# A change to a kernel

A Trainium2 kernel in raw Bass. Each change is traced through the code before it is run; then its result is given, and at the end why.

## The inputs

From the reference program:

~~~python
D_MODEL = 1024
BATCH = 1
SEQ = 256
DEPTH = 2
HEAD_DIM = 64
EPS = 1e-6
N_BRANCH = 3
CONV_WIDTH = D_MODEL
CONV_KERNEL = 31
RET_HEADS = 4
RET_QK_DIM = D_MODEL // RET_HEADS
RET_V_DIM = 2 * RET_QK_DIM
RET_CHUNK = 128
RET_THETA = 10000.0
ATTN_HEADS = D_MODEL // HEAD_DIM
ATTN_KV_HEADS = 4
ATTN_WINDOW = 128
ATTN_BLOCK = 128
ROPE_THETA = 500000.0
ROPE_DIM = HEAD_DIM // 4
IN_SPLITS = (
    2 * CONV_WIDTH,
    CONV_WIDTH,
    RET_HEADS * RET_QK_DIM,
    RET_HEADS * RET_QK_DIM,
    RET_HEADS * RET_V_DIM,
    RET_HEADS * RET_V_DIM,
    ATTN_HEADS * HEAD_DIM,
    ATTN_KV_HEADS * HEAD_DIM,
    ATTN_KV_HEADS * HEAD_DIM,
    ATTN_HEADS * HEAD_DIM,
    N_BRANCH * D_MODEL,
)
IN_WIDTH = sum(IN_SPLITS)
D_MIX = D_MODEL
N_Q_HEADS = 8
N_KV_HEADS = 2
GQA_GROUP = N_Q_HEADS // N_KV_HEADS
D_ATTN = N_Q_HEADS * HEAD_DIM
D_KV = N_KV_HEADS * HEAD_DIM
WINDOW = 128
ATT_BLOCK = 128
N_BUCKETS = 32
MAX_DISTANCE = 128
D_CONV = D_MIX // 4
CONV_WIDTH_2 = 3
def setup_inputs(seed=0):
    out = dict(first_inputs(seed))
    for name, value in second_inputs(seed + 1).items():
        if name != "x":
            out[name + "_2"] = value
    return out
def setup_inputs(seed=0):
    import zlib
    import numpy as np
    out = dict(_drawn_inputs(seed))
    spreads = {}
    factors = {'conv_b': 4.766,
     'conv_ln_g': 7.603,
     'conv_ln_b': 8.0,
     'q_norm_g': 8.0,
     'k_norm_g': 8.0,
     'attn_sink': 8.0,
     'norm1_g_2': 6.029,
     'norm2_g_2': 8.0,
     'q_norm_g_2': 8.0,
     'k_norm_g_2': 8.0,
     'attn_sink_2': 22.073,
     'sgu_b_2': 8.0,
     'out_norm_g_2': 6.944}
    for name, (base, spread) in spreads.items():
        noise = np.random.default_rng([zlib.crc32(name.encode()), seed]).standard_normal(out[name].shape)
        drawn = base * np.exp(spread * noise) if base else spread * noise
        out[name] = __import__('jax').numpy.asarray(drawn.astype(out[name].dtype))
    for name, factor in factors.items():
        out[name] = (out[name] * factor).astype(out[name].dtype)
    return out
~~~

## The kernel

This version passes the check below. Parts that the changes do not touch are left out, as marked.

~~~python
import numpy as np
from contextlib import ExitStack
import concourse.bass as bass
from concourse import mybir
F32 = mybir.dt.float32
F32R = mybir.dt.float32r
U32 = mybir.dt.uint32
ACT = mybir.ActivationFunctionType
ALU = mybir.AluOpType
AX = mybir.AxisListType
P = 128
DEPTH = 2
D = 1024
KT = D // P
T = 256
NT = T // P
EPS = 1e-6
TAPS = 31
PADC = TAPS // 2
UNIT = 2048
CH = 512
NEG = -1e30
GLU_A, GLU_B, CGATE, RQ, RK, RV, RG, AQ, AK, AV, AG, GL = (
    0, 1024, 2048, 3072, 4096, 5120, 7168, 9216, 10240, 10496, 10752, 11776)
class Plan:
    def __init__(self):
        self.steps, self.units, self.slots = [], 0, 0
    def add(self, name, kind, j=0, units=0, slots=0):
        self.steps.append(dict(name=name, kind=kind, j=j, u=self.units, nu=units, n=self.slots, ns=slots))
        self.units += units
        self.slots += slots
def plan_first():
    pl, src = Plan(), []
    def half_units(w, c0, rows=(0,)):
        for r0 in rows:
            for h in (0, 1):
                src.append((w, r0 + h * 512, c0, "A"))
    def wide_unit(w, c0):
        src.append((w, 0, c0, "B"))
    for j in range(4):
        wide_unit("w_in", GLU_B + 256 * j)
        pl.add("glu_b", "B", j, 1, 1)
        wide_unit("w_in", GLU_A + 256 * j)
        pl.add("glu_a", "B", j, 1, 1)
    for j in range(4):
        wide_unit("w_in", CGATE + 256 * j)
        pl.add("cgate", "B", j, 1, 1)
    half_units("w_in", AQ)
    pl.add("aq", "A", 0, 2, 2)
    half_units("w_in", AQ + CH)
    pl.add("aq", "A", 1, 2, 2)
    pl.add("tq", "T", 0)
    half_units("w_in", AK)
    pl.add("akv", "A", 0, 2, 2)
    pl.add("tq", "T", 1)
    half_units("w_in", AG)
    pl.add("agate", "A", 0, 2, 2)
    pl.add("tk", "T", 0)
    half_units("w_in", AG + CH)
    pl.add("agate", "A", 1, 2, 2)
    for h in range(4):
        wide_unit("w_in", RQ + 256 * h)
        pl.add("rq", "B", h, 1, 1)
        if h == 3:
            pl.add("conv_mean", "T")
        wide_unit("w_in", RK + 256 * h)
        pl.add("rk", "B", h, 1, 1)
    pl.add("conv_centre", "T")
    half_units("w_in", GL)
    pl.add("g0", "A", 0, 2, 2)
    pl.add("conv_var", "T")
    pl.add("conv_scale", "T")
    half_units("w_in", GL + CH)
    pl.add("g0", "A", 1, 2, 2)
    pl.add("attn_start", "T")
    half_units("w_conv_out", 0)
    pl.add("out0", "A", 0, 2, 2)
    between = ([("w_conv_out", CH, "out0", 1)] + [("w_in", RV + CH * c, "rv", c) for c in range(4)] +
               [("w_in", GL + 2048 + CH * c, "g2", c) for c in range(2)])
    for pair in range(8):
        pl.add("attn_probs", "T", pair)
        if pair < len(between):
            w, c0, name, c = between[pair]
            half_units(w, c0)
            pl.add(name, "A", c, 2, 2)
        pl.add("attn_values", "T", pair, slots=1)
    pl.add("attn_act", "T")
    for c in range(2):
        half_units("w_attn_out", CH * c)
        pl.add("out2", "A", c, 2, 2)
    pl.add("decays", "T")
    def rgate(c):
        half_units("w_in", RG + CH * c)
        pl.add("rgate", "A", c, 2, 2)
    rgate(0)
    pl.add("ret_scores", "T", 0)
    rgate(1)
    pl.add("ret_values", "T", 0, slots=2)
    pl.add("ret_scores", "T", 1)
    rgate(2)
    pl.add("ret_out", "T", 0)
    pl.add("ret_values", "T", 1, slots=2)
    pl.add("ret_scores", "T", 2)
    rgate(3)
    pl.add("ret_out", "T", 1)
    pl.add("ret_values", "T", 2, slots=2)
    pl.add("ret_scores", "T", 3)
    for c in range(2):
        half_units("w_in", GL + 1024 + CH * c)
        pl.add("g1", "A", c, 2, 2)
    pl.add("ret_out", "T", 2)
    pl.add("ret_values", "T", 3, slots=2)
    pl.add("ret_out", "T", 3)
    for c in range(2):
        half_units("w_ret_out", CH * c, (0, 1024))
        pl.add("out1", "A", c, 4, 2)
    pl.add("merge_act", "T")
    for c in range(2):
        half_units("w_out", CH * c)
        pl.add("final", "A", c, 2, 2)
    assert len(src) == pl.units
    return pl, src
PLAN1, SRC1 = plan_first()
U1 = PLAN1.units
class Steps:
    def __init__(self, engine, sem):
        self.engine, self.sem, self.n = engine, sem, 0
    def step(self, ins):
        ins.then_inc(self.sem, 1)
        self.n += 1
        return self.n
    def wait(self, n=None):
        self.engine.wait_ge(self.sem, self.n if n is None else n)
    def link(self, ins):
        self.step(ins)
        self.wait()
def arena(nc, base):
    at = [base]
    def place(name, shape, dtype=F32, offset=None):
        size = 4
        for s in shape[1:]:
            size *= s
        if offset is None:
# ... lines 144 to 166 left out
def first_layer(nc, env, l, inp):
# ... lines 168 to 218 left out
    with ExitStack() as cx:
        psA = cx.enter_context(nc.psum_tensor("f_psA", [P, 4, CH], F32))
        psS = cx.enter_context(nc.psum_tensor("f_psS", [P, 4, CH], F32))
        names = """in_x in_par in_bg raw0 raw1 hi_ready lo_ready unit_done acc_read small_ready small_read
            dve_step pool_step const_ready par_ready x_sq x_rstd x_norm h_hi_ready tanh_ready g_t
            a_sq a_ss a_rstd a_qn act_hi act_lo conv_y conv_sq conv_sd conv_u conv_t conv_p
            s_ready s_masked s_negmax s_exp s_sink pt_ready pt_read o_ready m_add
            decay_exp dec_arg dec_ready ro_ready r_var r_rstd r_og m_done x_done out_x""".split()
        S = {n: cx.enter_context(nc.semaphore("f_" + n)) for n in names}
# ... lines 228 to 233 left out
        by = {(s["name"], s["j"]): s for s in steps}
        small, m = {}, 0
        for name, count in (("norm", 4), ("tq0", 2), ("tq1", 2), ("tk", 2), ("conv", 2)):
# ... lines 237 to 248 left out
        def bias_of(branch):
            return inp["bgate"][bass.ds(l * 3 + branch, 1), :, :].rearrange("o p n -> p (o n)")
        with nc.Block() as block:
            @block.sync
            def _(sp):
                sp.dma_start(Xr[:, :, :], x_dram).then_inc(S["in_x"], 16)
                sp.dma_start(CO[:, :], inp["consts"][:, 0:n1]).then_inc(S["in_par"], 16)
                sp.dma_start(PA[:, :], inp["par1"][bass.ds(l, 1), :, :].rearrange("o p n -> p (o n)")).then_inc(S["in_par"], 16)
                def load(u, k):
                    src = inp["ws1"][bass.ds(l * U1 + u, 1), :, :].rearrange("o p n -> p (o n)")
# ... lines 259 to 266 left out
                sp.wait_ge(env["out_ada"], l * (16 * ADA_U) + 16 * ADA_U)
# ... lines 268 to 272 left out
            def _(pe):
                ident = con["ident"]
                pe.wait_ge(S["in_par"], 32)
# ... lines 276 to 290 left out
                pe.wait_ge(S["x_norm"], 2)
                transposes(small["norm"], tmpx)
                pe.wait_ge(S["small_read"], small["norm"] + 4)
                for s in steps:
# ... lines 295 to 333 left out
                    elif name == "tq":
                        for b in range(2):
                            bank = small_bank(small[f"tq{j}"] + b)
                            pe.wait_ge(S["a_qn"], NT * (j + 1))
# ... lines 338 to 343 left out
                    elif name == "tk":
                        for b in range(2):
                            bank = small_bank(small["tk"] + b)
                            pe.wait_ge(S["a_qn"], NT * 3)
# ... lines 348 to 436 left out
            def _(act):
# ... lines 438 to 457 left out
                for t in range(NT):
                    nc.scalar.activation(tg[:, t, :], Xr[:, t, :], ACT.Square, accum_out=SS[:, t:t + 1]).then_inc(S["x_sq"], 1)
                act.wait_ge(S["in_par"], 32)
                nc.scalar.activation(par["decay"], par["decay"], ACT.Exp).then_inc(S["decay_exp"], 1)
                heads(2)
                for kt in range(KT):
                    act.wait_ge(S["small_ready"], small["norm"] + kt // 2 + 1)
                    nc.scalar.activation(h_hi[:, kt, :], psS[:, (small["norm"] + kt // 2) % 4, (kt % 2) * T:(kt % 2 + 1) * T],
                                         ACT.Copy, scale=par["norm_g"][:, kt:kt + 1]).then_inc(S["h_hi_ready"], 1)
                asq = 0
                for s in steps:
# ... lines 469 to 480 left out
                    elif name in ("aq", "akv"):
                        w = CH if name == "aq" else 256
                        for t in range(NT):
                            if asq >= 4:
                                act.wait_ge(S["a_ss"], asq - 3)
                            nc.scalar.activation(tg[:, (asq % 4) // 2, (asq % 2) * CH:(asq % 2) * CH + w], psA[:, (n + t) % 4, 0:w],
                                                 ACT.Square).then_inc(S["a_sq"], 1)
# ... lines 488 to 505 left out
                    elif name in ("tq", "tk"):
                        m = small[f"tq{j}" if name == "tq" else "tk"]
                        dst = qT if name == "tq" else kT
                        for b in range(2):
                            act.wait_ge(S["small_read"], m + b)
                            act.wait_ge(S["small_ready"], m + b + 1)
                            k = (4 * j if name == "tq" else 0) + 2 * b
# ... lines 513 to 556 left out
            def _(pool):
                own = Steps(pool, S["pool_step"])
# ... lines 559 to 562 left out
                nc.gpsimd.memset(ones[:, :], 1.0 / D).then_inc(S["const_ready"], 1)
                nc.gpsimd.memset(vpad[:, :, 0:PADC], 0.0).then_inc(S["const_ready"], 1)
                nc.gpsimd.memset(vpad[:, :, PADC + T:VW], 0.0).then_inc(S["const_ready"], 1)
                own.wait()
                pool.wait_ge(S["x_sq"], NT)
                rstd(RS, SS, NT, 1.0 / D, S["x_rstd"])
                pool.wait_ge(S["x_norm"], NT)
                def modulation(u):
                    place = inp["ada"][bass.ds(l * ADA_U + u, 1), :, :].rearrange("o p n -> p (o n)")
                    if u:
                        pool.wait_ge(env["out_ada"], l * (16 * ADA_U) + u * 16)
                    pool.dma_start(ada, place).then_inc(env["in_ada"], 16)
                    pool.wait_ge(env["in_ada"], l * (16 * ADA_U) + (u * 16 + 16))
# ... lines 576 to 580 left out
                    parts = inp["mod_parts"][bass.ds(l * ADA_U + u, 1), :, :].rearrange("o p n -> p (o n)")
                    pool.dma_start(parts, ada[:, 0:256]).then_inc(env["out_ada"], 16)
                for u in range(6):
                    modulation(u)
                for i in range(6):
                    pool.wait_ge(S["a_ss"], i + 1)
                    w = 8 if i < 4 else 4
                    rstd(ARS[:, 8 * i:8 * i + w], ASS[:, 8 * i:8 * i + w], w, 1.0 / 64, S["a_rstd"])
                for u in range(6, ADA_U - 4):
# ... lines 590 to 593 left out
                for u in range(ADA_U - 4, ADA_U):
                    modulation(u)
            @block.vector
            def _(dve):
                own = Steps(dve, S["dve_step"])
# ... lines 599 to 615 left out
                dve.wait_ge(S["in_par"], 32)
# ... lines 617 to 621 left out
                dve.wait_ge(S["x_rstd"], 1)
                dve.wait_ge(S["in_x"], 16)
                for t in range(NT):
                    V.tensor_scalar(tmpx[:, t, :], Xr[:, t, :], RS[:, t:t + 1], None, ALU.mult).then_inc(S["x_norm"], 1)
                rests(2)
                for kt in range(KT):
                    dve.wait_ge(S["h_hi_ready"], kt - kt % 2 + 2)
# ... lines 629 to 634 left out
                def taps(upto):
                    for i in range(tap_next[0], min(upto, taps_total)):
# ... lines 637 to 641 left out
                        if k == 0:
                            if f == 0:
                                dve.wait_ge(S["const_ready"], 3)
# ... lines 645 to 668 left out
                for s in steps:
# ... lines 670 to 690 left out
                    elif name in ("aq", "akv"):
                        nh = 8 if name == "aq" else 4
                        for t in range(NT):
                            dve.wait_ge(S["a_sq"], asq + 1)
                            sq = tg[:, (asq % 4) // 2, (asq % 2) * CH:(asq % 2) * CH + nh * 64].rearrange("p (h n) -> p h n", n=64)
                            V.tensor_reduce(ASS[:, 8 * asq:8 * asq + nh], sq, AX.X, ALU.add).then_inc(S["a_ss"], 1)
                            asq += 1
                        for t in range(NT):
# ... lines 699 to 706 left out
                            dve.wait_ge(S["a_rstd"], i + 1)
# ... lines 708 to 712 left out
                            if nh == 8:
                                ins.then_inc(S["a_qn"], 1)
                            else:
                                own.link(ins)
                                V.tensor_copy(kx[:, :, 1, :], x).then_inc(S["a_qn"], 1)
                    elif name in ("rq", "rk"):
# ... lines 719 to 728 left out
                        if (name, j) == ("rq", 0):
                            dve.wait_ge(S["small_ready"], small["tk"] + 2)
# ... lines 731 to 872 left out
BIAS_N = 384
def plan_second():
    pl, src = Plan(), []
# ... lines 876 to 903 left out
ADA_U = 24
def prepare(nc, env, inp):
# ... lines 906 to 912 left out
    with ExitStack() as cx:
        psb = cx.enter_context(nc.psum_tensor("p_psb", [P, H2, CH], F32))
        names = "in_c in_rel x_copied c_tanh_ready c_sum c_ready neg_row bias_mm bias_rows bias_out".split()
        S = {n: cx.enter_context(nc.semaphore("p_" + n)) for n in names}
        with nc.Block() as block:
            @block.sync
            def _(sp):
                sp.dma_start(rel[0:32, :], inp["rel"]).then_inc(S["in_rel"], 16)
                sp.dma_start(pick[0:33, :], inp["pick"]).then_inc(S["in_rel"], 16)
                sp.dma_start(x_dram, inp["x"]).then_inc(S["x_copied"], 16)
                sp.wait_ge(S["x_copied"], 16)
            @block.scalar
            def _(act):
                act.dma_start(c_in[:, :], inp["c"]).then_inc(S["in_c"], 16)
# ... lines 927 to 939 left out
                    last = nc.tensor.matmul(psb[:, h, 0:BIAS_N], rel[0:33, h:h + 1].to_broadcast([33, P]), pick[0:33, :], start=True, stop=True)
                last.then_inc(S["bias_mm"], 1)
            @block.vector
            def _(dve):
                V = nc.vector
                dve.wait_ge(S["in_c"], 16)
                dve.wait_ge(S["c_tanh_ready"], 1)
                V.scalar_tensor_tensor(c_act[:, :], c_tanh[:, :], 1.0, c_in[:, :], ALU.add, ALU.mult).then_inc(S["c_sum"], 1)
                dve.wait_ge(S["c_sum"], 1)
                V.tensor_scalar(c_act[:, :], c_act[:, :], 0.5, None, ALU.mult).then_inc(S["c_ready"], 1)
                dve.wait_ge(S["bias_mm"], 1)
                V.tensor_copy(rows[:, :, :], psb[:, :, 0:BIAS_N]).then_inc(S["bias_rows"], 1)
        clear(nc, S)
def second_mixer(nc, env, l, inp):
    x_dram = env["xd"]
    pb = arena(nc, env["base"])
    h_hi, h_lo = env["h_hi"], env["h_lo"]
    Xr = pb("s_x", [P, NT, D])
    ident = pb("s_ident", [P, P])
    iota = pb("s_iota", [P, P])
    caus = pb("s_caus", [P, P])
    PA = pb("s_par", [P, P2N])
    par = {k: PA[:, a:a + n] for k, (a, n) in P2OFF.items()}
    mod = env["mod"]
    SH1, SC1, G1, SH2, SC2 = (mod[:, 8 * i:8 * i + 8] for i in range(5))
    bt = pb("s_bias", [P, H2, T])
    sgw = pb("s_sgw", [P, 4, P])
    keys = pb("s_keys", [P, 16, NE])
    NRAW, NW = 2, 3
    raw = pb("s_raw", [P, NRAW, UNIT])
    w_hi = pb("s_whi", [P, NW, UNIT], F32R)
    w_lo = pb("s_wlo", [P, NW, UNIT], F32R)
    mix_at = pb.at[0]
    a_hi = pb("s_ahi", [P, KT, T], F32R)
    a_lo = pb("s_alo", [P, KT, T], F32R)
    tmp = pb("s_tmp", [P, 4, CH])
    stat = pb("s_stat", [P, 192])
    minus_half = pb("s_mhalf", [P, 8])
    ones = pb("s_ones", [P, P])
    rt = pb("s_rt", [P, T])
    g1 = pb("s_g1", [P, D])
    late_at = pb.at[0]
    parts = pb("s_parts", [P, ADA_U, 256], offset=late_at)
    qn = pb("s_qn", [P, NT, CH])
    kd = pb("s_kd", [P, NT, 256])
    qT = pb("s_qT", [P, 4, T])
    kT = pb("s_kT", [P, 2, T])
    av = pb("s_av", [P, NT, P])
    su = pb("s_su", [P, NT, 256])
    sv = pb("s_sv", [P, NT, 256])
    ya = pb("s_ya", [P, NT, CH])
    ys = pb("s_ys", [P, NT, 256])
    ch = pb("s_ch", [P, 2, T])
    zp = pb("s_zp", [P, 2, T + 2])
    cy = pb("s_cy", [P, 2, T])
    sm = pb("s_sm", [P, 2, 768])
    pt = pb("s_pt", [P, 2, 384])
    top = pb.at[0]
    pb.at[0] = late_at
    qp = pb("s_qp", [P, 2, 2 * T])
    sc = pb("s_sc", [P, 2, 4, NE])
    sc2 = pb("s_sc2", [P, 2, 4, NE])
    tv = pb("s_tv", [P, 2, NT, 8, 16])
    ti = pb("s_ti", [P, 2, NT, 8, 16], U32)
    tf = pb("s_tf", [P, 2, NT, 8, 16])
    cand = pb("s_cand", [P, 2, NT, 256])
    cand2 = pb("s_cand2", [P, 2, NT, 256])
    bv = pb("s_bv", [P, NT, 8, 16])
    bp = pb("s_bp", [P, NT, 8, 16], U32)
    bx = pb("s_bx", [P, 2, NT, 8, 16], U32)
    bf = pb("s_bf", [P, 2, NT, 8, 16])
    iv = pb("s_iv", [P, 3, NT, 128])
    assert max(top, pb.at[0]) <= nc.sbuf_usable_end, (top, pb.at[0], nc.sbuf_usable_end)
    tmpx = tmp[:, :, :].rearrange("p (t a) n -> p t (a n)", t=NT)
    hots = tmp[:, :, :].rearrange("p (b a) (c s n) -> p b (a c) s n", b=2, c=2, n=16)
    SS, RS, ASS, ARS, NMX, SUM, ES, RDEN, NSINK, GS1, GS2, GSS, GRS, YSS, YRS, SS2, RS2, ESUM = (
        stat[:, a:b] for a, b in ((0, 2), (2, 4), (4, 28), (28, 52), (52, 68), (68, 84), (84, 100), (100, 116),
                                  (116, 124), (124, 132), (132, 140), (140, 148), (148, 156), (156, 160), (160, 164),
                                  (164, 166), (166, 168), (168, 184)))
    with ExitStack() as cx:
        psA = cx.enter_context(nc.psum_tensor("s_psA", [P, 4, CH], F32))
        psS = cx.enter_context(nc.psum_tensor("s_psS", [P, 4, CH], F32))
        names = """in_x in_par in_bias raw0 raw1 hi_ready lo_ready unit_done acc_read small_ready small_read
            dve_step pool_step const_ready in_parts mod_mm mod_here x_sq x_rstd x_norm h_hi_ready h_lo_ready a_sq a_ss a_rstd a_qn
            s_ready s_masked s_negmax s_exp s_sink pt_ready pt_read o_ready y_attn y_sq y_rstd
            g_sq g_ss g_rstd g_vn g_mm c_sq c_sd c_n a_hi_ready y_n w_masked g1_mm
            q_copied t_sub t_exp iv_ready x_done out_x g1_ready
            hot_ready numbered chosen""".split()
        S = {n: cx.enter_context(nc.semaphore("s_" + n)) for n in names}
        raw_in = [S["raw0"], S["raw1"]]
        steps = PLAN2.steps
        by = {(s["name"], s["j"]): s for s in steps}
        small, m = {}, 0
        for name, count in (("norm", 4), ("tq", 2), ("tk", 1), ("cmean", 1), ("tm", 3), ("norm2", 4), ("score", 8), ("picks", 3)):
            small[name] = m
            m += count
        n_mix = by[("mix", 0)]["n"]
        n_gate, n_heads = n_mix, n_mix + 1
        with nc.Block() as block:
            @block.sync
# ... lines 1040 to 1045 stand in the diff
                sp.dma_start(PA[:, :], inp["par2"][bass.ds(l, 1), :, :].rearrange("o p n -> p (o n)")).then_inc(S["in_par"], 16)
# ... lines 1047 to 1053 stand in the diff
                sp.dma_start(keys[:, :, :].rearrange("p g t -> p (g t)"), inp["keys"][bass.ds(l, 1), :, :].rearrange("o p n -> p (o n)")).then_inc(S["in_bias"], 16)
                rows = env["bias_rows"]
                sp.dma_start(bt[:, :, :], bass.AP(rows.tensor, P - 1, [[H2 * BIAS_N - 1, P], [BIAS_N, H2], [1, T]])).then_inc(S["in_bias"], 16)
                with sp.Fori(1, U2 // NRAW) as i:
                    for k in range(NRAW):
                        sp.wait_ge(S["lo_ready"], i * NRAW + (k + 1 - NRAW))
                        load(i * NRAW + k, k)
                sp.wait_ge(S["x_done"], 4)
                sp.dma_start(x_dram, Xr[:, :, :]).then_inc(S["out_x"], 16)
# ... lines 1063 to 1069 stand in the diff
                    return psS[:, i % 4, :]
                def two_tiles(m, tile, ready=None):
                    bank = small_bank(m)
                    for kk in range(2):
# ... lines 1074 to 1084 stand in the diff
                pe.wait_ge(S["h_lo_ready"], 1)
                for s in steps:
                    name, kind, j, n = s["name"], s["kind"], s["j"], s["n"]
                    if s["ns"] and n + s["ns"] > 4 and kind != "T":
                        if name == "pq" and j >= 4:
                            pe.wait_ge(S["q_copied"], j - 3)
                        else:
                            pe.wait_ge(S["acc_read"], n + s["ns"] - 4)
                    if kind in "BC":
                        u = s["u"]
                        pe.wait_ge(S["lo_ready"], u + 1)
                        wh, wl = w_hi[:, u % NW, :], w_lo[:, u % NW, :]
                        for f in range(2):
                            for kt in range(KT):
                                c = kt * 256
                                if kind == "B":
                                    ops = [(w[:, c + f * P:c + (f + 1) * P], x[:, kt, :]) for w, x in fp32_pieces(wh, wl, h_hi, h_lo)]
                                else:
                                    ops = [(x[:, kt, f * P:(f + 1) * P], w[:, c:c + 256]) for x, w in fp32_pieces(h_hi, h_lo, wh, wl)]
                                for i, (a, b) in enumerate(ops):
                                    last = nc.tensor.matmul(psA[:, n % 4, f * T:(f + 1) * T], a, b,
                                                            start=kt == 0 and i == 0, stop=kt == KT - 1 and i == 2)
                        last.then_inc(S["unit_done"], 1)
                        if name == "pq":
                            if j:
                                peer_scores(j - 1)
                    elif kind == "A":
                        if name == "out":
                            pe.wait_ge(S["small_read"], small["tm"] + 3)
                            pe.wait_ge(S["c_n"], 2)
                        xh, xl = (a_hi, a_lo) if name == "out" else (h_hi, h_lo)
                        for v in range(2):
                            u = s["u"] + v
                            pe.wait_ge(S["lo_ready"], u + 1)
                            wh, wl = w_hi[:, u % NW, :], w_lo[:, u % NW, :]
                            for t in range(NT):
                                for k in range(4):
                                    kt = 4 * v + k
                                    for i, (x, w) in enumerate(fp32_pieces(xh, xl, wh, wl)):
                                        last = nc.tensor.matmul(psA[:, (n + t) % 4, :], x[:, kt, t * P:(t + 1) * P], w[:, k * CH:(k + 1) * CH],
                                                                start=v == 0 and k == 0 and i == 0, stop=v == 1 and k == 3 and i == 2)
                            last.then_inc(S["unit_done"], 1)
                    elif name == "mix":
                        pe.wait_ge(S["a_qn"], 2)
                        for b in range(2):
                            two_tiles(small["tq"] + b, lambda kk, t: qn[:, t, (2 * b + kk) * P:(2 * b + kk + 1) * P])
                        pe.wait_ge(S["a_qn"], 4)
                        two_tiles(small["tk"], lambda kk, t: kd[:, t, kk * P:(kk + 1) * P])
                        bank = small_bank(small["cmean"])
                        pe.wait_ge(S["c_sq"], 1)
                        for k in range(2):
                            last = nc.tensor.matmul(bank[:, 0:T], ones[:, :], ch[:, k, :], start=k == 0, stop=k == 1)
                        last.then_inc(S["small_ready"], 1)
                        pe.wait_ge(S["acc_read"], n_gate - 3)
                        pe.wait_ge(S["g_vn"], 1)
                        pe.wait_ge(S["w_masked"], 1)
                        for t in range(NT):
                            for g in range(4):
                                last = nc.tensor.matmul(psA[:, n_gate % 4, t * 256 + g * 64:t * 256 + (g + 1) * 64], sgw[:, g, :],
                                                        sv[:, t, g * 64:(g + 1) * 64], start=True, stop=True)
                        last.then_inc(S["g_mm"], 1)
                        pe.wait_ge(S["small_read"], small["cmean"] + 1)
                        def scores(p):
                            if p:
                                pe.wait_ge(S["s_masked"], 2 * p)
                            for hh in range(2):
                                r = slice(64 * hh, 64 * hh + 64)
                                nc.tensor.matmul(psS[:, hh, 0:P], qT[r, p, 0:P], kT[r, p // 2, 0:P], start=True, stop=True)
                                last = nc.tensor.matmul(psS[:, hh, P:P + T], qT[r, p, P:T], kT[r, p // 2, :], start=True, stop=True)
                            last.then_inc(S["s_ready"], 1)
                        scores(0)
                        for p in range(4):
                            if p < 3:
                                scores(p + 1)
                            pe.wait_ge(S["s_exp"], p + 1)
                            if p:
                                pe.wait_ge(S["pt_read"], 2 * p)
                            for hh in range(2):
                                for c in range(3):
                                    last = nc.tensor.transpose(psS[:, 2 + hh, c * P:(c + 1) * P], sm[:, p % 2, hh * 384 + c * P:hh * 384 + (c + 1) * P], ident[:, :])
# ... lines 1165 to 1176 left out
                        pe.wait_ge(S["mod_here"], 1)
# ... lines 1178 to 1186 left out
                    elif name == "norm2":
                        pe.wait_ge(S["x_norm"], 2 * NT)
                        for b in range(4):
                            two_tiles(small["norm2"] + b, lambda kk, t: tmpx[:, t, (2 * b + kk) * P:(2 * b + kk + 1) * P])
                        pe.wait_ge(S["h_lo_ready"], 2)
# ... lines 1192 to 1208 left out
            def _(act):
# ... lines 1210 to 1218 left out
                def h_heads(first, gain, shift):
                    for kt in range(KT):
                        act.wait_ge(S["small_ready"], first + kt // 2 + 1)
                        nc.scalar.activation(h_hi[:, kt, :], psS[:, (first + kt // 2) % 4, (kt % 2) * T:(kt % 2 + 1) * T], ACT.Identity,
                                             scale=gain[:, kt:kt + 1], bias=shift[:, kt:kt + 1]).then_inc(S["h_hi_ready"], 1)
# ... lines 1224 to 1230 left out
                for t in range(NT):
                    nc.scalar.activation(g1[:, :], Xr[:, t, :], ACT.Square, accum_out=SS[:, t:t + 1]).then_inc(S["x_sq"], 1)
                    act.wait_ge(S["x_sq"], t + 1)
                act.wait_ge(S["in_par"], 64)
                heads(2)
                act.wait_ge(S["mod_here"], 1)
                h_heads(small["norm"], GS1, SH1)
                for s in steps:
# ... lines 1239 to 1241 left out
                    if name in ("q", "kvsu"):
                        act.wait_ge(S["unit_done"], s["u"] + s["nu"])
                        w = CH if name == "q" else P
                        for t in range(NT):
                            i = (0 if name == "q" else 2) + t
                            nc.scalar.activation(tmp[:, i, 0:w], psA[:, (n + t) % 4, 0:w], ACT.Square).then_inc(S["a_sq"], 1)
# ... lines 1248 to 1290 left out
                    elif name == "norm2":
                        act.wait_ge(S["x_done"], 4)
                        for t in range(NT):
                            nc.scalar.activation(g1[:, :], Xr[:, t, :], ACT.Square, accum_out=SS2[:, t:t + 1]).then_inc(S["x_sq"], 1)
                            act.wait_ge(S["x_sq"], 3 + t)
# ... lines 1296 to 1308 left out
            def _(pool):
                own = Steps(pool, S["pool_step"])
# ... lines 1311 to 1314 left out
                nc.gpsimd.memset(ones[:, :], 1.0 / 256).then_inc(S["const_ready"], 1)
                nc.gpsimd.memset(zp[:, :, 0:2], 0.0).then_inc(S["const_ready"], 1)
                own.wait()
                pool.wait_ge(S["x_sq"], NT)
                rstd(RS, SS, NT, 1.0 / D, S["x_rstd"])
                for i in range(4):
                    pool.wait_ge(S["a_ss"], i + 1)
                    w = 8 if i < 2 else 2
                    rstd(ARS[:, 8 * i - 6 * max(0, i - 2):8 * i - 6 * max(0, i - 2) + w], ASS[:, 8 * i - 6 * max(0, i - 2):8 * i - 6 * max(0, i - 2) + w],
                         w, 1.0 / 64, S["a_rstd"])
# ... lines 1325 to 1330 left out
                pool.wait_ge(S["x_sq"], 2 * NT)
                rstd(RS2, SS2, NT, 1.0 / D, S["x_rstd"])
# ... lines 1333 to 1350 left out
            def _(dve):
                own = Steps(dve, S["dve_step"])
# ... lines 1353 to 1361 left out
                def h_rests(first, gain, shift, done):
                    for kt in range(KT):
                        dve.wait_ge(S["h_hi_ready"], done + kt - kt % 2 + 2)
# ... lines 1365 to 1373 left out
                        ins.then_inc(S["h_lo_ready"], 1) if kt == KT - 1 else own.step(ins)
                def x_norm(rs):
                    for t in range(NT):
                        V.tensor_scalar(tmpx[:, t, :], Xr[:, t, :], rs[:, t:t + 1], None, ALU.mult).then_inc(S["x_norm"], 1)
                tmp2 = sm[:, :, :].rearrange("p a n -> p (a n)")[:, 0:1024].rearrange("p (a n) -> p a n", a=4)
                dve.wait_ge(S["in_par"], 64)
                own.step(V.tensor_scalar(par["qg"], par["qg"], 0.125, None, ALU.mult))
                own.step(V.tensor_scalar(NSINK, par["sink"], -1.0, None, ALU.mult))
                dve.wait_ge(S["x_rstd"], 1)
                x_norm(RS)
                dve.wait_ge(S["mod_mm"], 1)
# ... lines 1385 to 1388 left out
                V.tensor_tensor(GS1, GS1, par["norm1_g"], ALU.mult).then_inc(S["mod_here"], 1)
                dve.wait_ge(S["mod_here"], 1)
# ... lines 1391 to 1395 left out
                for s in steps:
# ... lines 1397 to 1402 left out
                    if name in ("q", "kvsu"):
# ... lines 1404 to 1406 left out
                        for t in range(NT):
                            dve.wait_ge(S["a_sq"], i0 + t + 1)
                            V.tensor_reduce(ASS[:, at[i0 + t]:at[i0 + t] + nh], tmp[:, i0 + t, 0:nh * 64].rearrange("p (h n) -> p h n", n=64),
                                            AX.X, ALU.add).then_inc(S["a_ss"], 1)
                        for t in range(NT):
# ... lines 1412 to 1420 left out
                            dve.wait_ge(S["a_rstd"], i + 1)
# ... lines 1422 to 1425 left out
                            if nh == 8:
                                ins.then_inc(S["a_qn"], 1)
                            else:
                                own.link(ins)
                                V.tensor_copy(kx[:, :, 1, :], x).then_inc(S["a_qn"], 1)
# ... lines 1431 to 1440 left out
                    elif name == "cc":
                        dve.wait_ge(S["const_ready"], 2)
# ... lines 1443 to 1456 left out
                    elif name == "mix":
                        dve.wait_ge(S["g_sq"], 1)
                        V.tensor_reduce(GSS, tmp[:, 0, :].rearrange("p (g n) -> p g n", n=64), AX.X, ALU.add).then_inc(S["g_ss"], 1)
                        for b in range(2):
                            dve.wait_ge(S["small_ready"], small["tq"] + b + 1)
                            V.tensor_copy(qT[:, 2 * b:2 * b + 2, :].rearrange("p a n -> p (a n)"), psS[:, (small["tq"] + b) % 4, :]).then_inc(S["small_read"], 1)
                        dve.wait_ge(S["small_ready"], small["tk"] + 1)
                        V.tensor_copy(kT[:, :, :].rearrange("p a n -> p (a n)"), psS[:, small["tk"] % 4, :]).then_inc(S["small_read"], 1)
# ... lines 1465 to 1506 left out
                        dve.wait_ge(S["x_sq"], 2)
# ... lines 1508 to 1531 left out
                    elif name == "norm2":
                        dve.wait_ge(S["x_rstd"], 2)
                        x_norm(RS2)
# ... lines 1535 to 1616 left out
def peer(nc, env, l, inp):
# ... lines 1618 to 1644 left out
    with ExitStack() as cx:
# ... lines 1646 to 1651 left out
        S = {n: cx.enter_context(nc.semaphore("e_" + n)) for n in names}
        in_d, in_u = [S["raw_d0"], S["raw_d1"]], [S["raw_u0"], S["raw_u1"]]
        pairs = NE // 2
        with nc.Block() as block:
            @block.sync
            def _(sp):
                n1 = COFF["iota"][0]
                sp.dma_start(ident[:, :], inp["consts"][:, 0:P]).then_inc(S["in_const"], 16)
                sp.dma_start(iota[:, :], inp["consts"][:, n1:n1 + P]).then_inc(S["in_const"], 16)
                def load(x, b):
                    sp.dma_start(raw_d[:, b, :], inp["down"][bass.ds(l * NE + x, 1), :, :].rearrange("o p n -> p (o n)")).then_inc(in_d[b], 16)
                def load_up(x, b):
                    sp.dma_start(raw_u[:, b, :], inp["up"][bass.ds(l * NE + x, 1), :, :].rearrange("o p n -> p (o n)")).then_inc(in_u[b], 16)
# ... lines 1665 to 1679 left out
            def _(pool):
                with pool.Fori(0, T // TURN) as i:
                    for g in range(RING):
                        pool.wait_ge(S["hot1_ready"], i * RING + (g + 1))
                        gates = gT[:, bass.ds(i * TURN + g * GROUP, GROUP)].rearrange("p (a n) -> p a n", n=1).to_broadcast([P, GROUP, NE])
# ... lines 1685 to 1738 left out
            def _(act):
                def to_w(i, g):
                    act.wait_ge(S["w_mm"], i * RING + (g + 1))
                    nc.scalar.activation(W[:, :, bass.ds(i * TURN + g * GROUP, GROUP)], psW[:, g % 2, :].rearrange("p (k n) -> p n k", k=GROUP),
# ... lines 1743 to 1789 left out
            def _(dve):
                V = nc.vector
                def one_hots(i, g, first):
                    if not first:
                        dve.wait_ge(S["w_mm"], (i - 1) * RING + (g + 1))
                    tokens = bass.ds(i * TURN + g * GROUP, GROUP)
# ... lines 1796 to 1805 left out
                def weigh(x, b):
                    dve.wait_ge(S["gelu_done"], x + 1)
                    key = bass.ds(x, 1)
# ... lines 1809 to 1851 left out
def program(nc, inp):
    env = dict(xd=inp["out"], bias_rows=inp["bias_rows"])
    persistent(nc, env)
    prepare(nc, env, inp)
    with nc.Fori(0, DEPTH) as l:
        first_layer(nc, env, l, inp)
    with nc.Fori(0, DEPTH) as l:
        second_mixer(nc, env, l, inp)
        peer(nc, env, l, inp)
# ... lines 1861 to 1866 left out
def constants():
# ... lines 1868 to 1877 left out
    parts = dict(
# ... lines 1879 to 1883 left out
    out = np.concatenate([parts[k].astype(f) for k in CONSTS], axis=1)
# ... lines 1885 to 1903 left out
def second_arrays(c_2, rel_bias_2, w_ada_2, b_ada_2, norm1_g_2, norm2_g_2, w_in_2, q_norm_g_2, k_norm_g_2, attn_sink_2,
# ... lines 1905 to 1909 left out
    ada = np.empty((DEPTH * ADA_U, P, UNIT), f)
    par = np.empty((DEPTH, P, P2N), f)
    for l in range(DEPTH):
        for u, (w, r0, c0, layout) in enumerate(SRC2):
            ws2[l * U2 + u] = unit_array(weights[w][l], r0, c0, layout)
        for u in range(ADA_U):
            ada[l * ADA_U + u] = unit_array(w_ada_2[l], 0, 256 * u, "B")
# ... lines 1917 to 1936 left out
def kernel(x, norm_g, w_in, b_gate, conv_dw, conv_b, conv_ln_g, conv_ln_b, ret_decay, q_norm_g, k_norm_g, attn_sink,
# ... lines 1938 to 1949 left out
    inp = {name: nc.dram_tensor(name, a.shape, mybir.dt.from_np(a.dtype), kind="ExternalInput").ap() for name, a in arrays.items()}
    inp["bias_rows"] = nc.dram_tensor("bias_rows", (P, H2, BIAS_N), F32, kind="Internal").ap()
    inp["mod_parts"] = nc.dram_tensor("mod_parts", (DEPTH * ADA_U, P, 256), F32, kind="Internal").ap()
    inp["out"] = nc.dram_tensor("out", (P, NT, D), F32, kind="ExternalOutput").ap()
    program(nc, inp)
    r = run_bass_kernel_spmd(nc, [arrays], core_ids=[0])
    return np.ascontiguousarray(r.results[0]["out"].transpose(1, 0, 2)).reshape(1, T, D)
~~~

## The check

Each version is built for the chip and then run in the instruction-level simulator with its race detector on. The run must end, and the outputs must be finite and agree with the reference within bounds. A version can fail by a data race, a semaphore race, a deadlock, NaN or inf, wrong values, a read of memory that it has not written, or a refusal by the build. The simulator fills memory that was never written with NaN and refuses most reads of bytes that still belong to an earlier tile.

## Change 1, to the kernel above

~~~diff
--- before.py
+++ after.py
@@ -1040,6 +1040,10 @@
             def _(sp):
                 sp.dma_start(Xr[:, :, :], x_dram).then_inc(S["in_x"], 16)
                 n1 = COFF["iota"][0]
+                quarter = ADA_U // 4
+                for i in range(4):
+                    sp.dma_start(parts[:, i * quarter:(i + 1) * quarter, :],
+                                 inp["mod_parts"][bass.ds(l * ADA_U + i * quarter, quarter), :, :].rearrange("u p n -> p u n")).then_inc(S["in_parts"], 16)
                 sp.dma_start(ident[:, :], inp["consts"][:, 0:P]).then_inc(S["in_par"], 16)
                 sp.dma_start(iota[:, :], inp["consts"][:, n1:n1 + P]).then_inc(S["in_par"], 16)
                 sp.dma_start(caus[:, :], inp["consts"][:, n1 + P:n1 + 2 * P]).then_inc(S["in_par"], 16)
@@ -1047,7 +1051,6 @@
                 def load(u, k):
                     src = inp["ws2"][bass.ds(l * U2 + u, 1), :, :].rearrange("o p n -> p (o n)")
                     sp.dma_start(raw[:, k, :], src).then_inc(raw_in[k], 16)
-                sp.dma_start(parts[:, :, :], inp["mod_parts"][bass.ds(l * ADA_U, ADA_U), :, :].rearrange("u p n -> p u n")).then_inc(S["in_parts"], 16)
                 for k in range(NRAW):
                     load(k, k)
                 sp.dma_start(sgw[:, :, :].rearrange("p g t -> p (g t)"), inp["sgw"][bass.ds(l, 1), :, :].rearrange("o p n -> p (o n)")).then_inc(S["in_bias"], 16)
@@ -1063,7 +1066,6 @@
                 sp.wait_ge(S["out_x"], 16)
             @block.tensor
             def _(pe):
-                pe.wait_ge(S["in_par"], 64)
                 def small_bank(i):
                     if i >= 4:
                         pe.wait_ge(S["small_read"], i - 3)
@@ -1074,11 +1076,13 @@
                         for t in range(NT):
                             last = nc.tensor.transpose(bank[:, kk * T + t * P:kk * T + (t + 1) * P], tile(kk, t), ident[:, :])
                     last.then_inc(S["small_ready"], 1)
-                pe.wait_ge(S["in_parts"], 16)
                 pe.wait_ge(S["const_ready"], 1)
                 for c in range(48):
+                    if c % 12 == 0:
+                        pe.wait_ge(S["in_parts"], 16 * (c // 12 + 1))
                     last = nc.tensor.matmul(psA[:, 3, c:c + 1], parts[:, c // 2, (c % 2) * P:(c % 2 + 1) * P], ones[:, 0:1], start=True, stop=True)
                 last.then_inc(S["mod_mm"], 1)
+                pe.wait_ge(S["in_par"], 64)
                 pe.wait_ge(S["x_norm"], NT)
                 for b in range(4):
                     two_tiles(small["norm"] + b, lambda kk, t: tmpx[:, t, (2 * b + kk) * P:(2 * b + kk + 1) * P])
~~~

### Trace

1. Hunk by hunk.
   - Hunk 1 adds `quarter = ADA_U // 4` and four SP DMAs into `parts[:, i*quarter:(i+1)*quarter, :]`. Each carries `.then_inc(S["in_parts"], 16)`, and they stand ahead of the `ident`, `iota`, `caus` and `PA` loads.
   - Hunk 2 removes the single whole-`parts` DMA, which added 16 to the same semaphore.
   - Hunk 3 removes `pe.wait_ge(S["in_par"], 64)` from the top of the PE stream.
   - Hunk 4 removes `pe.wait_ge(S["in_parts"], 16)`, adds `pe.wait_ge(S["in_parts"], 16 * (c // 12 + 1))` at every twelfth `c`, and puts the `in_par` wait after `mod_mm`.

2. Shapes and indices. `ADA_U = 24`, so `quarter = 6`. The DMAs fill units 0-5, 6-11, 12-17 and 18-23, and the source rows are `l*24 + 6i`, six at a time. For `l = 1, i = 3` that is rows 42-47 of the 48 in `mod_parts`. Each side is viewed as [128, 6, 256], so shapes agree and nothing runs out of bounds.

3. Does each PE group read the quarter it waited for? `c = 0..11` reads units 0-5 after a wait for 16. `c = 12..23` reads 6-11 after 32. `c = 24..35` reads 12-17 after 48, and `c = 36..47` reads 18-23 after 64. The index arithmetic is right. Whether each count proves its quarter landed is taken up in step 7.

4. Is `ident` or another constant read before the moved `in_par` wait? The 48 matmuls take `parts` and `ones`. `ones` is written by the Pool memset that increments `const_ready`, and PE keeps `pe.wait_ge(S["const_ready"], 1)`. The first `ident` use is in `two_tiles(small["norm"] + b, ...)`, after the new `in_par` wait for 64, which is all four of that semaphore's DMAs. Closed by that wait.

5. Does the earlier load collide with something sharing `late_at`? `parts` spans 24*256*4 = 24576 bytes. The overlay that follows is qn 4096, kd 2048, qT 4096, kT 2048, av 1024, su 2048, sv 2048, ya 4096, ys 2048, which is 23552, then ch to 25600. `zp`, the buffer Pool clears at the start, begins at 25600, beyond `parts`. The `qn` and `kd` results depend on `w_in_2` matmuls that PE issues after the modulation matmuls and after `h_lo_ready`. By then PE has passed the wait for 64, and `mod_mm` has released the gain path. No new overlap.

6. Is `mod_parts` complete in DRAM? In `first_layer`, SP has `sp.wait_ge(env["out_ada"], l * (16 * ADA_U) + 16 * ADA_U)`, so each layer's 24 stores are waited for before the second loop begins. The DMAs move only within SP's own stream and cross no printed wait. Closed.

7. Can the wait for 16 be met by the wrong increments? SP issues the four quarter DMAs back to back, with no wait between them and one semaphore. Both sides have 128 partitions as slowest dimension, so by the Trainium skill's DMA page each runs on k = 16 engines and each engine posts its own +1.
   - The same page states that engines finish independently and completion is not FIFO per issuing engine. It also warns that two in-flight DMAs on one semaphore let a wait for 16·(k+1) pass before DMA k has landed.
   - Concretely, let engines 0-7 finish quarters 0 and 1 while engines 8-15 have finished neither. The count is 8 + 8 = 16.
   - PE passes the first wait and reads units 0-5 with the partitions served by engines 8-15 still missing.
   - Ring order on one engine does not repair this, since nothing orders different engines.

8. The waits for 32 and 48 fail likewise: increments of quarters 2 and 3 can stand in for missing ones of quarters 0-2. Only 64 is unambiguous, because it is the sum of all four. The removed form had one DMA and one wait for its full count, so this ambiguity is new.

9. Do other shared semaphores behave this way in the printed code? `in_par` is waited for at 64, its total. `raw0` and `raw1` are separate per slot, with `lo_ready` gating reuse. `in_ada` is waited for after every single load. None relies on a partial count among concurrent DMAs.

10. Deadlock: the increments total 64 and the largest wait is 64, while SP issues the four loads with only the `Xr` DMA before them. No cycle appears. PE writes only psA bank 3 here, as before.

11. Weighing. The one fault is the partial waits on `in_parts`, which increments of different in-flight DMAs can meet. The possible stale read of `parts` is its consequence, so a data-race report is second in rank. The forecast is a semaphore race at the first `in_parts` wait.

Verdict before the run: it fails with a semaphore race (chance of passing: 9 in 100).

### Result

The version failed with a semaphore race.

~~~text
SemaphoreRace: PE (I-5726) waits for semaphore $178 s_in_parts >= 16, which can be met by SP (I-5635) (incremented it to 16) and also by SP (I-5656) (incremented it to 64): on hardware the wait may pass after either.
~~~

## Trying a fix

Step 7 found this: `s_in_parts` ($178) >= 16 is PE's wait (I-5726) at `c == 0`; SP's I-5635 took the count to 16, I-5656 to 64. Each quarter needs its own count. Four semaphores provide that, covering step 8's waits too, and keep the loads concurrent.

~~~diff
--- before.py
+++ after.py
@@ -1021,5 +1021,5 @@
         psS = cx.enter_context(nc.psum_tensor("s_psS", [P, 4, CH], F32))
         names = """in_x in_par in_bias raw0 raw1 hi_ready lo_ready unit_done acc_read small_ready small_read
-            dve_step pool_step const_ready in_parts mod_mm mod_here x_sq x_rstd x_norm h_hi_ready h_lo_ready a_sq a_ss a_rstd a_qn
+            dve_step pool_step const_ready in_parts0 in_parts1 in_parts2 in_parts3 mod_mm mod_here x_sq x_rstd x_norm h_hi_ready h_lo_ready a_sq a_ss a_rstd a_qn
             s_ready s_masked s_negmax s_exp s_sink pt_ready pt_read o_ready y_attn y_sq y_rstd
             g_sq g_ss g_rstd g_vn g_mm c_sq c_sd c_n a_hi_ready y_n w_masked g1_mm
@@ -1044,5 +1044,5 @@
                 for i in range(4):
                     sp.dma_start(parts[:, i * quarter:(i + 1) * quarter, :],
-                                 inp["mod_parts"][bass.ds(l * ADA_U + i * quarter, quarter), :, :].rearrange("u p n -> p u n")).then_inc(S["in_parts"], 16)
+                                 inp["mod_parts"][bass.ds(l * ADA_U + i * quarter, quarter), :, :].rearrange("u p n -> p u n")).then_inc(S[f"in_parts{i}"], 16)
                 sp.dma_start(ident[:, :], inp["consts"][:, 0:P]).then_inc(S["in_par"], 16)
                 sp.dma_start(iota[:, :], inp["consts"][:, n1:n1 + P]).then_inc(S["in_par"], 16)
@@ -1080,5 +1080,5 @@
                 for c in range(48):
                     if c % 12 == 0:
-                        pe.wait_ge(S["in_parts"], 16 * (c // 12 + 1))
+                        pe.wait_ge(S[f"in_parts{c // 12}"], 16)
                     last = nc.tensor.matmul(psA[:, 3, c:c + 1], parts[:, c // 2, (c % 2) * P:(c % 2 + 1) * P], ones[:, 0:1], start=True, stop=True)
                 last.then_inc(S["mod_mm"], 1)
~~~

Each wait for 16 now asks for the full count of the one DMA on its semaphore, so no other quarter can meet it. The mixer's list grows from 59 to 62 names; with `s_in_parts` at $178, numbering in list order would end at $225, under 256. A left-out line naming `in_parts` would break the build, and `clear` likely covers all of `S`. Both risks look small; a pass is expected. Chance of passing: 93 in 100.

The patched version passed the check.

The run confirms that a semaphore for each quarter ends the race; the patched version was not run on a chip. The patch cures the fault. It adds no wait and keeps the four early loads and the later `in_par` wait, giving up three more semaphores. The last number `$225` and `clear` covering all of `S` rest on numbering order and left-out lines, as the forecast allows. No printed line shows another place to mend.

## Why change 1 failed

The rule is in the message, and the Trainium skill's DMA page agrees: the engines of a DMA finish independently, and two in-flight DMAs on one semaphore let a wait pass early. By that page a chip could be harmed too (not run). The replaced kernel had one load of `parts` and one wait for its full 16, so no other increment could count towards that wait.

The trace in hindsight. The forecast was right, and step 7 decided it. Recounted and holding: `quarter = 6`, rows 42-47, 24576 bytes for `parts`, 23552 and 25600 in the overlay, 64 for `in_par`.

Step 9's "None relies on a partial count among concurrent DMAs" can be checked only for the waits it lists: in `second_mixer` three loads share `in_bias`, whose waits are left out. Step 5 takes placement without padding, though part of `arena` is left out.

The stale read that step 11 ranks second is the same fault's consequence, and the patched version's separate semaphores remove it. The result settles step 7, while steps 5 and 6 are supported by the patched version passing with the same early loads.

To carry over. When one DMA is split into several that are in flight together, check whether any wait for less than their total shares a semaphore among them: on a shared semaphore a count below the full sum does not show that a given piece has landed, while the full sum, or a semaphore per load, does. A later load's increment does no harm where that load is ordered after the wait, or after the increments that the wait counts.
